# A change to a kernel

A Trainium2 kernel in raw Bass. Each change is traced through the code before it is run; then its result is given, and at the end why.

## The inputs

From the reference program:

~~~python
D_MODEL = 1024
BATCH = 1
SEQ = 1024
DEPTH = 2
GRID_W = 64
CTX_LEN = 256
CHUNK = 128
A_HEADS = 4
A_HEAD_DIM = 128
A_W = A_HEADS * A_HEAD_DIM
B_GROUPS = 4
B_GROUP_DIM = 128
B_W = B_GROUPS * B_GROUP_DIM
AB_IN = 3 * A_W + 2 * B_W
AB_OUT = A_W + B_W
C_HEADS = 16
C_KV_HEADS = 4
C_GROUP = C_HEADS // C_KV_HEADS
C_HEAD_DIM = 64
C_Q_W = C_HEADS * C_HEAD_DIM
C_KV_W = C_KV_HEADS * C_HEAD_DIM
C_IN = 2 * C_Q_W + 2 * C_KV_W
WINDOW = 128
Q_BLOCK = 128
ROPE_BASE = 10000.0
NORM_EPS = 1e-6
NEG_INF = -1e30
N_EVEN = (DEPTH + 1) // 2
N_ODD = DEPTH // 2
DEPTH_2 = 1
D_MIX = D_MODEL
ATTN_WIDTH = D_MIX // 2
HEAD_DIM = 64
N_HEADS = ATTN_WIDTH // HEAD_DIM
CONV_WIDTH = D_MIX - ATTN_WIDTH
CONV_GROUPS = CONV_WIDTH // HEAD_DIM
CONV_K = 31
D_IN = 3 * ATTN_WIDTH + N_HEADS + 2 * CONV_WIDTH
D_FF = int(math.ceil((8 * D_MODEL / 3) / 256) * 256)
N_MOD = 6
EPS = 1e-6
_drawn_inputs = setup_inputs
def setup_inputs(seed=0):
    out = dict(first_inputs(seed))
    for name, value in second_inputs(seed + 1).items():
        if name != "x":
            out[name + "_2"] = value
    return out
def setup_inputs(seed=0):
    import zlib
    import numpy as np
    out = dict(_drawn_inputs(seed))
    spreads = {}
    factors = {'ctx': 4.029,
     'norm_g': 7.674,
     'ada_b': 2.875,
     'v_norm_g': 8.0,
     'spatial_b': 8.0,
     'sink_logit': 8.0,
     'final_g': 2.745,
     'conv_b_2': 40.727,
     'conv_ln_g_2': 16.024,
     'conv_ln_b_2': 64.0,
     'mix_pre_g_2': 3.199,
     'mix_post_g_2': 10.475,
     'ffn_pre_g_2': 3.107,
     'ffn_post_g_2': 12.303,
     'ada_b_2': 3.614}
    for name, (base, spread) in spreads.items():
        noise = np.random.default_rng([zlib.crc32(name.encode()), seed]).standard_normal(out[name].shape)
        drawn = base * np.exp(spread * noise) if base else spread * noise
        out[name] = __import__('jax').numpy.asarray(drawn.astype(out[name].dtype))
    for name, factor in factors.items():
        out[name] = (out[name] * factor).astype(out[name].dtype)
    return out
~~~

## The kernel

This version passes the check below. Parts that the changes do not touch are left out, as marked.

~~~python
import math
from contextlib import ExitStack
import numpy as np
import concourse.bass as bass
from concourse import mybir
F32 = mybir.dt.float32
F32R = mybir.dt.float32r
ALU = mybir.AluOpType
ACT = mybir.ActivationFunctionType
AX = mybir.AxisListType
P = 128
D = 1024
KT = D // P
T = 1024
C = 256
HALF = 512
NB_T = T // P
EPS = 1e-6
NEG = -1e30
# ... lines 20 to 49 left out
def shape_tables():
# ... lines 51 to 55 left out
        both = np.concatenate([np.cos(ang) * s, -np.sin(ang) * s], axis=1)
# ... lines 57 to 60 left out
    both = np.concatenate([np.cos(ang) * s, -np.sin(ang) * s], axis=1)
# ... lines 62 to 71 left out
    left = np.where(m >= q, 0.0, -NEG)
# ... lines 73 to 81 left out
def plan():
# ... lines 83 to 87 left out
        tl.append(dict(kind=kind, name=name, layer=layer, group=group, part=part, ws=ws, kts=kts,
                       mid=mid, last=last, h=h, **kw))
# ... lines 90 to 92 left out
        tl.append(dict(kind=kind, name=name, **kw))
    def ada_beside(*vs):
        return [(v, k, x, slot("raw", ("ada", v, k, x), None)) for v in vs for k in range(KT) for x in range(2)]
    def adav(v, n, first=KT):
# ... lines 97 to 200 left out
    def ada_pool(v, half):
        tiles = [(v, k, x, slot("raw", ("ada", v, k, x), None)) for k in range(4 * half, 4 * half + 4) for x in range(2)]
# ... lines 203 to 319 left out
    def hidden(ch, p, w, last=True, **kw):
        lin(("fi", ch, p), "fi", ch, p, w, last=last, **kw)
    def hidden_out(ch, p, w, last=True, gs=(0, 1)):
# ... lines 323 to 340 left out
    def ada_half(half):
        tiles = [(11, k, x, slot("raw", ("ada", 11, k, x), None)) for k in range(4 * half, 4 * half + 4) for x in range(2)]
# ... lines 343 to 396 left out
def program(nc, a, marks, old):
    TL, SLOTS = plan()
    ctx = ExitStack()
    with ctx:
        slab = ctx.enter_context(nc.sbuf_tensor("slab", [P, 227328 // 4], F32))
        base = [None]
        def at(name, shape, dt, off):
            return nc.alloc_sbuf_tensor_at(name, [P] + shape, dt, offset=BASE + off)
        BASE = 1152
        HREG, WREG, XREG = 0, 81920, 122880
        MREG = 163840
        HXH, HXL = at("HXH", [KT, T], F32R, HREG), at("HXL", [KT, T], F32R, HREG + 32768)
        HCH, HCL = at("HCH", [KT, C], F32R, HREG + 65536), at("HCL", [KT, C], F32R, HREG + 73728)
# ... lines 410 to 420 left out
        def small(name, shape, dt=F32):
# ... lines 422 to 435 left out
        IDF, IDR, ONF = small("IDF", [P]), small("IDR", [P], F32R), small("ONF", [P])
        MOD = small("MOD", [12, 2, KT])
        MX, SU, RC = ([small(f"{n}{b}", [4]) for b in range(2)] for n in ("MX", "SU", "RC"))
# ... lines 439 to 445 left out
        EX = o[0]
# ... lines 447 to 469 left out
        KS, VS = at("KS", [4, T + C], F32R, XREG), at("VS", [10, 4, P], F32R, XREG + 20480)
# ... lines 471 to 474 left out
        PB = [at(f"PB{b}", [4, 642], F32, HREG + 16384 + 10272 * b) for b in range(2)]
        PTH, PTL = at("PTH", [5, HALF], F32R, HREG + 36928), at("PTL", [5, HALF], F32R, HREG + 47168)
# ... lines 477 to 482 stand in the diff
        CSUM, CRST = at("CSUM", [T], F32, M), at("CRST", [T], F32, M + 4096)
        CSQ = [at(f"CSQ{b}", [T], F32, M + 8192 + 4096 * b) for b in range(2)]
# ... lines 485 to 510 left out
        PS = ctx.enter_context(nc.psum_tensor("PS", [P, 8, HALF], F32))
# ... lines 512 to 524 left out
        def did(semaphore, *names, by=1):
            counts[semaphore.name] = counts.get(semaphore.name, 0) + by
            for n in names:
                marks[n] = (semaphore, counts[semaphore.name])
        def so_far(semaphore):
            return counts[semaphore.name]
        def upto(*name):
            return of(*name)[1]
        def of(*name):
            name = name[0] if len(name) == 1 else name
            if not old:
                return products_done, 1
            s, v = old[name]
            return semaphores[s.name], v
# ... lines 539 to 542 left out
        products_done, scalar_done = sem("products_done"), sem("scalar_done")
        vector_done, gpsimd_done = sem("vector_done"), sem("gpsimd_done")
# ... lines 545 to 561 left out
        rq_loaded, g_loaded, ot_stored, nb_loaded = (
            [sem(f"{n}{b}") for b in range(2)]
            for n in ("rq_loaded", "g_loaded", "ot_stored", "nb_loaded"))
        HOME = {e["name"]: e["home"] for e in TL if e.get("home")}
# ... lines 566 to 625 left out
        PV_LAG, OTT_AT, OTA_AT = {"c": 3, "f": 2}, {"c": 11, "f": 13}, {"c": 13, "f": 14}
        PT_RING = {"c": 5, "f": 8}
        def spread(which):
            steps = 32 if which == "c" else 16
            tiles = {}
            for z in range(steps):
                n = tcount(z + 1, which) - tcount(z, which)
                for x, u in enumerate(AT[which][n]):
                    tiles.setdefault(4 * z + u, []).append((z, x))
# ... lines 635 to 640 stand in the diff
            return max(TB[which][z, x] for x in range(tile_count(z, which)))
        def weights_of(z, i4):
            return (PB2E, PB2O)[z % 2][z // 2 % 2][i4]
        def step_at(u, at, steps):
            z = (u - at) // 4
            return z if (u - at) % 4 == 0 and 0 <= z < steps else None
# ... lines 647 to 686 left out
        cur, only = 0, None
# ... lines 688 to 728 left out
        def bank(name, b, n=HALF, p0=0, p1=P):
# ... lines 730 to 754 left out
        def x_rows(part, tb, n=1):
# ... lines 756 to 773 left out
        CO_STARTS = (131, 132)
# ... lines 775 to 779 left out
        def store_out(queue, part, tb, x, g=slice(0, 2)):
# ... lines 781 to 786 left out
        def _(sp):
            with nc.allow_non_contiguous_dma(reason="small parameters"):
                sp.dma_start(IDF[:, :], a["t_ident"]).then_inc(rows_loaded, 16)
# ... lines 790 to 824 left out
            def load_q(b):
                kv, hf = b // 2, b % 2
                if b < 2:
                    for j in range(4):
                        sp.wait_ge(q_stored[j], upto("qst", ("q", 1, "h1"), j))
                if b == 1:
                    sp.wait_ge(products_done, upto("job", ("g", 1, "h1")))
                if b >= 2:
                    sp.wait_ge(products_done, upto("sc", "c", 16 * (b - 1) - 1))
                for x in range(2):
                    for half in range(2):
                        src = QXD[x][64 * half:64 * half + 64, 2 * kv:2 * kv + 2, hf * HALF:(hf + 1) * HALF]
                        for o_ in (slice(0, 64), slice(64, P)):
                            sp.dma_start(QS[b % 2][x][o_, half:4:2, :].bitcast(F32), src).then_inc(rq_loaded[b % 2], 16)
                            did(rq_loaded[b % 2], ("rql", b), by=16)
# ... lines 840 to 846 stand in the diff
                    sp.wait_ge(vector_done, upto("XW", 1))
                    sp.wait_ge(products_done, upto("job", ("g", 1, "h1")))
                sp.dma_start(GT[b % 2][:, :, :],
                             GD[:, 2 * kv:2 * kv + 2, hf * HALF:(hf + 1) * HALF]).then_inc(g_loaded[b % 2], 16)
                did(g_loaded[b % 2], ("gl", b), by=16)
            def load_qk(hd):
# ... lines 853 to 861 left out
                for dst, src in ((QH2, QHD), (QL2, QLD), (KS2, None)):
                    for o_, kd in ((slice(0, 64), KHD), (slice(64, P), KLD)):
                        sp.dma_start(dst[b][o_, :].bitcast(F32), (kd if src is None else src)[own_, p_, :]).then_inc(qk_loaded[b], 16)
                        did(qk_loaded[b], ("qkl", hd), by=16)
            def load_nb(hd):
                if hd >= 2:
                    sp.wait_ge(vector_done, upto("mx", "f", 4 * (2 * (hd - 2) + 1) + 3))
# ... lines 869 to 898 left out
            def load_rows(n):
                if n == 1:
                    sp.wait_ge(products_done, upto("sc", "c", 111))
                else:
                    sp.wait_ge(vector_done, upto("mx", "f", 55))
                for pair in range(4 if n == 1 else 2):
                    if n == 1:
                        sp.wait_ge(ot_stored[0], upto("ost", "c", 2 * pair))
                    elif pair == 0:
                        sp.wait_ge(ot_stored[0], upto("ost", "f", 0))
                        sp.wait_ge(ot_stored[1], upto("ost", "f", 1))
                    else:
                        sp.wait_ge(ot_stored[0], upto("ost", "f", 2))
                        sp.wait_ge(ot_stored[1], upto("ost", "f", 3, 0))
# ... lines 913 to 934 stand in the diff
                if f == 8:
                    store_v()
# ... lines 937 to 944 left out
                    load_rows(2)
# ... lines 946 to 1010 left out
        def _(pool):
            g = nc.gpsimd
            def split(n):
                r, m = RPOS[n], HALF
                pool.wait_ge(raw_loaded[r], upto("raw", n))
                if SLOTS[n][1][:2] == ("b2", "f"):
# ... lines 1017 to 1019 left out
                    g.tensor_tensor(WFL[:, :], RAW[:, r, 0:8 * KT], WFH[:, :].bitcast(F32), ALU.subtract).then_inc(gpsimd_done, 1)
# ... lines 1021 to 1042 left out
                g.tensor_tensor(WL[:, sw, 0:m], raw_of(n)[:, 0:m], WH[:, sw, 0:m].bitcast(F32), ALU.subtract).then_inc(gpsimd_done, 1)
# ... lines 1044 to 1060 left out
            def ada_tile(v, k, x, n):
                acc, cond = ada_acc(v, None, x)[:, :], CS[:, k, 2:3] if v >= 6 else CS[:, k, 0:1]
                pool.wait_ge(raw_loaded[RPOS[n]], upto("raw", n))
                if k == 0:
                    g.tensor_scalar(acc, raw_of(n), cond, 0.0, ALU.mult, ALU.add).then_inc(gpsimd_done, 1)
                else:
                    pool.wait_ge(gpsimd_done, so_far(gpsimd_done))
                    tmp = ATMP[1 if v < 8 else 0 if v < 11 else 2][:, :]
                    g.tensor_scalar(tmp, raw_of(n), cond, 0.0, ALU.mult, ALU.add).then_inc(gpsimd_done, 1)
                    did(gpsimd_done, ("ada_product", v, k, x))
                    pool.wait_ge(gpsimd_done, upto("ada_product", v, k, x))
                    g.tensor_tensor(acc, tmp, acc, ALU.add).then_inc(gpsimd_done, 1)
                did(gpsimd_done, ("ada_acc", v, None, k, x), ("rawfree", n))
            def page_weights(e):
# ... lines 1075 to 1083 left out
                def low(pg, i):
# ... lines 1085 to 1088 left out
                    g.tensor_tensor(WL[:, unit_slot(u), :], src, WH[:, unit_slot(u), :].bitcast(F32), ALU.subtract).then_inc(gpsimd_done, 1)
# ... lines 1090 to 1115 left out
            for e in TL:
# ... lines 1117 to 1146 left out
                ahead = [x["ws"][-1] for x in TL[:TL.index(e)] if x.get("ws")]
# ... lines 1148 to 1153 left out
                left = list(e["ada"])
                if left:
                    done[0] = left[-1][-1] + 1
                if e["kind"] == "attc":
                    pool.wait_ge(products_done, upto("job", ("adac", 5, 1)))
                    pool.wait_ge(vector_done, upto("kr", ("q", 1, "h1"), 3))
                    pool.wait_ge(products_done, upto("job", ("g", 1, "h1")))
# ... lines 1161 to 1176 stand in the diff
                            n = (4 * (s % 2) + i4 + 1) * P
                            pool.wait_ge(vector_done, upto("rc", "f", 4 * s + i4))
                            x = weights_of(s, i4)[:, :]
                            g.tensor_scalar(x, x, RC[s % 2][:, i4:i4 + 1], 1.0, ALU.mult, ALU.mult).then_inc(gpsimd_done, 1)
                            did(gpsimd_done, ("P", "f", s, i4))
                            if left and i4 in (0, 3):
                                ada_tile(*left.pop(0))
            split_until(len(SLOTS))
        @block.tensor
        def _(pe):
            mm = nc.tensor.matmul
            def three(out, wh, wl, xh, xl, first, last, group=True):
                kw = {} if group else {"skip_group_check": True}
                mm(out, wh, xh, start=first, stop=False, **kw)
                mm(out, wh, xl, start=False, stop=False, **kw)
                return mm(out, wl, xh, start=False, stop=last, **kw)
            def stat(name, n, part):
# ... lines 1194 to 1198 left out
                mm(bank(name, 0, w), ONF[:, :], sum_of(n, part)[:, 0:w], start=True, stop=True).then_inc(products_done, 1)
                did(products_done, ("job", name))
                if n == 2:
# ... lines 1202 to 1204 left out
                    mm(bank(name, 1, w), EPSM[:, :], SUM2[part][:, 0:w], start=False, stop=True).then_inc(products_done, 1)
# ... lines 1206 to 1315 left out
            for e in TL:
# ... lines 1317 to 1477 left out
                elif kind == "dft":
                    for x, r in enumerate((e["odd"], e["odd"] + 2)):
                        for q in range(2):
                            for i in range(2):
# ... lines 1482 to 1485 left out
                                for cs in range(2):
                                    w_ = slice(cs * 256, cs * 256 + 256)
# ... lines 1488 to 1495 left out
                elif kind == "dftc":
                    pe.wait_ge(vector_done, upto("AB", 9))
                    hc = [x[:, :, :].rearrange("p k c -> p (k c)") for x in (HCH, HCL)]
                    for kt in range(2):
                        n = e["ws"][kt]
                        pe.wait_ge(gpsimd_done, upto("w", n))
                        for cs in range(2):
                            w_ = slice(cs * 256, cs * 256 + 256)
# ... lines 1504 to 1518 left out
                elif kind == "yrows":
                    ch, half = e["ch"], e["half"]
                    off = PARTS[part][0] + half * 256
                    for k in range(KT):
                        pe.wait_ge(vector_done, upto("yadd", ch - 1, k // 4, part))
                        for t2 in range(2):
                            mm(bank(name, 2 * t2 + k // 4)[:, (k % 4) * P:(k % 4 + 1) * P],
                               Y[:, k, off + t2 * P:off + (t2 + 1) * P], IDF[:, :], is_transpose=True, start=k % 4 == 0, stop=False, skip_group_check=True)
                    for t2 in range(2):
# ... lines 1528 to 1536 left out
                        did(products_done, ("rows", part, 2 * half + t2), ("job", name),
                            *[("used", n) for w_ in e["wout"] for n in w_ if half + t2 == 2])
                elif kind == "attc":
                    pe.wait_ge(*of("free", prev[name][0]))
                    pe.wait_ge(vector_done, upto("nsk"))
                    tiles = spread("c")
                    for u in range(max(tiles) + PV_LAG["c"] + 1):
                        s, h = u // 4, u % 4
                        if u == min(tiles):
                            pe.wait_ge(*of("free", prev[name][1]))
                        if s < 32:
                            kv, i = s // 8, s % 8
                            sb = 2 * (u % 2)
                            if u >= 2:
                                pe.wait_ge(vector_done, upto("mx", "c", u - 2))
                            pe.wait_ge(rq_loaded[(s // 4) % 2], upto("rql", s // 4))
                            q = slice((i % 4) * P, (i % 4 + 1) * P)
                            qh, ql = (QS[(s // 4) % 2][x][:, h, q] for x in range(2))
                            p0 = 1 if i in (0, 7) else 0
                            b0 = i - 1 if i > 0 else 0
                            nblk = 3 - p0
                            A_ = PS[:, sb, (1 + p0) * P:HALF]
                            kx = KS[:, kv, b0 * P:(b0 + nblk) * P]
                            mm(A_, qh, kx, start=True, stop=False, skip_group_check=True)
                            mm(A_, ql, kx, start=False, stop=True, skip_group_check=True)
                            B_ = PS[:, sb + 1, 0:256]
                            mm(B_, qh, KS[:, kv, T:T + C], start=True, stop=False)
                            ins = mm(B_, ql, KS[:, kv, T:T + C], start=False, stop=True)
                            hd = kv * 4 + h
                            if i == 0 or (h < 2 and i in (1, 7)):
                                sink = (PS[:, sb, p0 * P + 127:p0 * P + 128] if h < 2 else PS[:, sb + 1, 256:257])
# ... lines 1568 to 1600 stand in the diff
                    for u in range(max(tiles) + PV_LAG["f"] + 1):
                        s, i4 = u // 4, u % 4
                        if u == 6:
                            conv_sums(("cvar", "x"), 2)
                        if u == min(tiles) + PV_LAG["f"]:
                            pe.wait_ge(*of("free", prev[name][1]))
                        if s < 16:
# ... lines 1608 to 1613 left out
                            else:
                                pe.wait_ge(vector_done, upto("mx", "f", u - 2))
                            pe.wait_ge(qk_loaded[hd % 2], upto("qkl", hd))
                            q = slice(i * P, (i + 1) * P)
                            for b in range(G + 1):
                                w_ = min(n - b * HALF, HALF)
# ... lines 1620 to 1628 left out
                        for z, j in tiles.get(u - PV_LAG["f"], []):
                            tb, hd, G = TB["f"][z, j], z // 2, z % 2
                            c0 = max(0, j - 4 * G) * P
                            last = j == 4 * G + 3
# ... lines 1633 to 1636 left out
                            pe.wait_ge(vector_done, upto("ptl", "f", tb))
                            mm(PS[:, 6 + z % 2, c0:HALF], VS2[hd % 2][:, j, :], PT2H[:, tb % PT_RING["f"], c0:HALF],
                               start=j == 0, stop=False, skip_group_check=True)
                            mm(PS[:, 6 + z % 2, c0:HALF], VS2[hd % 2][:, j, :], PT2L[:, tb % PT_RING["f"], c0:HALF],
                               start=False, stop=last, skip_group_check=True).then_inc(products_done, 1)
                            did(products_done, ("pvt", "f", tb), *([("pv", "f", z)] if last else []))
                        for z, j in tiles.get(u, []):
                            tb = TB["f"][z, j]
                            if tb >= 2:
                                pe.wait_ge(vector_done, upto("ptl", "f", tb - 2))
# ... lines 1647 to 1652 left out
                        if u in WO_STARTS:
                            if u == 71:
                                pe.wait_ge(vector_done, upto("mx", "f", 63))
                            lin_step(next(x for x in TL if x["name"] == ("wo", 0, "h0")), *WO_STARTS[u])
        @block.scalar
        def _(act):
            A = nc.scalar.activation
            stg, outn = [0], []
            def high_q(name, j):
                act.wait_ge(vector_done, upto("kr", name, j))
                at_ = QLINS.index(name)
# ... lines 1664 to 1672 left out
                act.dma_start(QXD[x][:, group * 4 + j, off:off + w], SQ[x][j][:, :].bitcast(F32)).then_inc(q_stored[j], 16)
                did(q_stored[j], ("qst", name, j), by=16)
# ... lines 1675 to 1680 stand in the diff
                did(scalar_done, ("pth", "c", tb))
            def weights_high2(z, j):
                tb, c0 = TB["f"][z, j], max(0, j - 4 * (z % 2)) * P
                act.wait_ge(products_done, upto("tr", "f", tb))
                if tb >= PT_RING["f"]:
                    act.wait_ge(products_done, upto("pvt", "f", tb - PT_RING["f"]))
                A(PT2H[:, tb % PT_RING["f"], c0:HALF], PS[:, 4 + tb % 2, c0:HALF], ACT.Copy).then_inc(scalar_done, 1)
                did(scalar_done, ("pth", "f", tb))
            def pv_act(z):
                act.wait_ge(products_done, upto("pv", "c", z))
                if z:
                    act.wait_ge(vector_done, upto("ota", z - 1))
# ... lines 1693 to 1712 left out
            def conv_square(j):
                act.wait_ge(vector_done, upto("cc", j))
                if j >= 2:
                    act.wait_ge(vector_done, upto("csqr", 1))
# ... lines 1717 to 1723 stand in the diff
                did(ot_stored[b % 2], ("ost", "c", b), by=16)
            def store_low(name):
# ... lines 1726 to 1732 left out
            def split_home(group, off, j, lo):
                if group == "v2":
                    return VSD[off + j * P:off + (j + 1) * P, :, lo, :]
                return {"q2": (QHD, QLD), "k2": (KHD, KLD)}[group][lo][:, j, off:off + HALF]
# ... lines 1737 to 1749 left out
            for e in TL:
# ... lines 1751 to 1754 left out
                if kind == "params":
# ... lines 1756 to 1773 left out
                    A(IDR[:, :], IDF[:, :], ACT.Copy).then_inc(scalar_done, 1)
# ... lines 1775 to 1798 left out
                elif kind == "sum":
                    n = e["n"]
                    w = PARTS[part][1]
                    for i, k in enumerate(e.get("ks", range(KT))):
# ... lines 1803 to 1813 left out
                        first = name in HOME and k == 0
                        A(sum_of(n, part)[:, 0:w] if first else tm(name, i, w), src, ACT.Square).then_inc(scalar_done, 1)
# ... lines 1816 to 2146 left out
                elif kind in ("abfetch", "abload"):
# ... lines 2148 to 2165 left out
                    hh = HXH[:, n, :] if n < 8 else HCH[:, 4 * (n - 8):4 * (n - 7), :].rearrange("p k c -> p (k c)")
# ... lines 2167 to 2286 left out
                elif kind == "attc":
                    tiles = spread("c")
                    for u in range(4 * 31 + OTT_AT["c"] + 1):
# ... lines 2290 to 2297 left out
                        if s < 32:
                            i = s % 8
                            lo = (128 if i in (0, 7) else 0) + h // 2
                            x = PB[s % 2][:, h, lo:641 + h // 2]
                            act.wait_ge(vector_done, upto("mx", "c", u))
                            A(x, x, ACT.Exp, scale=-1.0, bias=MX[s % 2][:, h:h + 1],
                              accum_out=SU[s % 2][:, h:h + 1]).then_inc(scalar_done, 1)
# ... lines 2305 to 2310 left out
                elif kind == "attf":
                    tiles = spread("f")
                    for u in range(4 * 15 + OTT_AT["f"] + 1):
# ... lines 2314 to 2323 left out
                        if s < 16:
                            n = (4 * (s % 2) + i4 + 1) * P
                            x = weights_of(s, i4)[:, :]
                            act.wait_ge(vector_done, upto("mx", "f", u))
                            A(x, x, ACT.Exp, scale=-1.0, bias=MX[s % 2][:, i4:i4 + 1],
                              accum_out=SU[s % 2][:, i4:i4 + 1]).then_inc(scalar_done, 1)
# ... lines 2330 to 2355 left out
        def _(dve):
            v = nc.vector
            def rope(name, j, off, w, dst=None):
# ... lines 2359 to 2371 left out
                v.tensor_tensor(x if dst is None else dst, x, y, ALU.add).then_inc(vector_done, 1)
                did(vector_done, ("kr", name, j), ("tm", (name, 2 * j + 1)), *([("tm", (name, 2 * j))] if dst is not None else []))
            def low_q(name, j):
                dve.wait_ge(scalar_done, upto("sq", name, j, 0))
                v.tensor_tensor(SQ[1][j][:, :], RX[j][:, :], SQ[0][j][:, :].bitcast(F32), ALU.subtract).then_inc(vector_done, 1)
                did(vector_done, ("sq", name, j, 1))
            def pv_dve(z):
# ... lines 2379 to 2383 left out
                o_ = OT[b % 2][:, :, i * P:(i + 1) * P]
                v.tensor_tensor(o_[0:64], src[0:64, 0, :, :], OTT[0:64, :, :], ALU.add).then_inc(vector_done, 1)
# ... lines 2386 to 2393 stand in the diff
                    dve.wait_ge(g_loaded[b % 2], upto("gl", b))
                    v.tensor_tensor(OT[b % 2][:, :, :], OT[b % 2][:, :, :], GT[b % 2][:, :, :], ALU.mult).then_inc(vector_done, 1)
                    did(vector_done, ("og", b))
# ... lines 2397 to 2411 left out
            def low_rows(n, part, ks):
                b = 0 if part == "h0" else 1
                for k in ks:
                    if part == "h0" and n == 1:
                        dve.wait_ge(gpsimd_done, upto("ada_acc", 10, None, KT - 1, 1))
                        if k == 1:
                            dve.wait_ge(products_done, upto("pvt", "c", TB["c"][31, 1]))
                        if k > 1:
                            dve.wait_ge(products_done, upto("pv", "c", 31))
                    if part == "h0" and n == 2:
                        if k >= 4:
                            dve.wait_ge(products_done, upto("tr", "f", TB["f"][15, {7: 4, 6: 6, 5: 7, 4: 7}[k]]))
# ... lines 2424 to 2426 left out
                    v.tensor_tensor(hs(part, k, 1), rows_of(n, part, k), hs(part, k, 0).bitcast(F32), ALU.subtract).then_inc(vector_done, 1)
# ... lines 2428 to 2430 left out
            for e in TL:
# ... lines 2432 to 2450 left out
                elif kind == "small":
                    dve.wait_ge(scalar_done, upto("swh"))
                    dve.wait_ge(scalar_done, upto("smallh"))
                    v.tensor_tensor(SWL[:, :, :].rearrange("p h q -> p (h q)"), bank(name, 0),
                                        SWH[:, :, :].rearrange("p h q -> p (h q)").bitcast(F32), ALU.subtract).then_inc(vector_done, 1)
                    did(vector_done, ("free", name))
                    v.tensor_tensor(CHL[:, :], CHRAW[:, :], CHH[:, :].bitcast(F32), ALU.subtract).then_inc(vector_done, 1)
                    did(vector_done, "small_split")
                elif kind == "adav":
                    vv, n = e["v"], e["n"]
                    for k in e["ks"]:
                        for x in range(2):
                            w_ = e["ws"][k]
                            dve.wait_ge(raw_loaded[RPOS[w_]], upto("raw", w_))
# ... lines 2465 to 2533 left out
                elif kind in ("stat", "statpost"):
# ... lines 2535 to 2538 left out
                    v.reciprocal(rstd_of(n, part, w), r_[:, 0:w]).then_inc(vector_done, 1)
                    did(vector_done, ("rstd", n, part))
                    dve.wait_ge(vector_done, so_far(vector_done))
                elif kind == "apply":
# ... lines 2543 to 2552 left out
                    def lo(i):
                        k = ks[i]
                        dve.wait_ge(scalar_done, upto("hi", n, part, k))
                        v.scalar_tensor_tensor(hs(part, k, 1), tm(name, i, w), shift(n, part, k), hs(part, k, 0).bitcast(F32),
                                               ALU.add, ALU.subtract).then_inc(vector_done, 1)
# ... lines 2558 to 2761 left out
                elif kind == "abload":
                    n = e["a"]
                    hl = HXL[:, n, :] if n < 8 else HCL[:, 4 * (n - 8):4 * (n - 7), :].rearrange("p k c -> p (k c)")
                    hh = HXH[:, n, :] if n < 8 else HCH[:, 4 * (n - 8):4 * (n - 7), :].rearrange("p k c -> p (k c)")
# ... lines 2766 to 2833 left out
                elif kind == "pages":
# ... lines 2835 to 2845 left out
                    def hidden_low(pg, p):
# ... lines 2847 to 2850 left out
                        v.tensor_tensor(AHL[:, x, c0:c0 + HALF], tm(name, t), AHH[:, x, c0:c0 + HALF].bitcast(F32),
                                        ALU.subtract).then_inc(vector_done, 1)
# ... lines 2853 to 2900 left out
                elif kind == "yrows":
                    for t2 in range(2):
# ... lines 2903 to 2915 left out
                        v.reciprocal(r, r).then_inc(vector_done, 1)
# ... lines 2917 to 2986 left out
                elif kind == "flog":
                    FA, FB, FC = (x[0:8, :] for x in FL)
                    dve.wait_ge(scalar_done, upto("fln"))
                    v.tensor_tensor(FC, FC, FB, ALU.subtract).then_inc(vector_done, 1)
# ... lines 2991 to 2996 left out
                elif kind == "cmean":
                    dve.wait_ge(scalar_done, upto("cmu"))
                    for j in range(4):
                        v.tensor_tensor(CA[:, j, :], CA[:, j, :], CRST[:, :], ALU.subtract).then_inc(vector_done, 1)
# ... lines 3001 to 3012 left out
                elif kind == "attc":
                    dve.wait_ge(masks_loaded, upto("masksm"))
                    tiles = spread("c")
# ... lines 3016 to 3025 stand in the diff
                            low(z, ti)
                        z = step_at(u, OTA_AT["c"], 32)
                        if z is not None:
                            pv_dve(z)
                        if s < 32:
                            i = s % 8
                            lo, x = (128 if i in (0, 7) else 0), h // 2
                            mask = {0: MK0, 7: MK7}.get(i, MKM)
                            src = PS[:, 2 * (u % 2):2 * (u % 2) + 2, :].rearrange("p b n -> p (b n)")[:, 127 + lo + x:768 + x]
                            dve.wait_ge(products_done, upto("sc", "c", u))
                            if s >= 2:
                                dve.wait_ge(products_done, upto("tr", "c", last_tile(s - 2, "c")))
                            v.tensor_tensor_reduce(out=PB[s % 2][:, h, lo + x:641 + x], in0=src, in1=mask[:, x:641 - lo + x],
# ... lines 3039 to 3051 stand in the diff
                            low_rows(1, "h0", CO_LOW[u])
                elif kind == "attf":
                    tiles = spread("f")
                    def low2(z, j):
                        tb, c0 = TB["f"][z, j], max(0, j - 4 * (z % 2)) * P
                        w_ = tb % PT_RING["f"]
# ... lines 3058 to 3061 left out
                        dve.wait_ge(scalar_done, upto("pth", "f", tb))
                        v.tensor_tensor(PT2L[:, w_, c0:HALF], PS[:, 4 + tb % 2, c0:HALF],
                                        PT2H[:, w_, c0:HALF].bitcast(F32), ALU.subtract).then_inc(vector_done, 1)
                        did(vector_done, ("ptl", "f", tb))
                    for u in range(4 * 15 + OTA_AT["f"] + 1):
# ... lines 3067 to 3081 left out
                        if 1 <= u <= 64:
                            y, b, hh = u - 1, (u - 1) // 4 % 2, (u - 1) % 4
                            dve.wait_ge(scalar_done, upto("exp", "f", y))
                            if y >= 8:
                                dve.wait_ge(gpsimd_done, upto("P", "f", y // 4 - 2, hh))
                            v.reciprocal(RC[b][:, hh:hh + 1], SU[b][:, hh:hh + 1]).then_inc(vector_done, 1)
# ... lines 3088 to 3097 left out
                        if u in CONV_TAIL[0:4]:
                            x = CRST[:, CONV_TAIL.index(u) * 256:(CONV_TAIL.index(u) + 1) * 256]
                            v.reciprocal(x, x).then_inc(vector_done, 1)
# ... lines 3101 to 3128 left out
~~~

## The check

Each version is built for the chip and then run in the instruction-level simulator with its race detector on. The run must end, and the outputs must be finite and agree with the reference within bounds. A version can fail by a data race, a semaphore race, a deadlock, NaN or inf, wrong values, a read of memory that it has not written, or a refusal by the build. The simulator fills memory that was never written with NaN and refuses most reads of bytes that still belong to an earlier tile. The race detector takes semaphore waits and drains, with what follows from them, as order. Queue order serves between TensorE's matmuls and transposes, except in the row-tile case below; on another engine it does not order a compute instruction's write after an earlier compute instruction's read, whatever the distance. It also counts as data races, when nothing orders them, two engines on one PSUM bank and 32-partition quadrant, reads included; two matmuls from different row tiles of one tiling mode into one bank and quadrant; and two Pool instructions in which different Q7 cores both read or both write the same 16 partitions, the cores being counted from each operand's start partition. A wait on an engine's compute instruction covers its earlier compute instructions. Most reads of SBUF or PSUM bytes last written under another tensor's name are refused, padding included.

## Change 1, to the kernel above

~~~diff
--- before.py
+++ after.py
@@ -477,6 +477,8 @@
         OT = [at(f"OT{b}", [2, HALF], F32, M + 8192 + 4096 * b) for b in range(2)]
         GT = [at(f"GT{b}", [2, HALF], F32, M + 16384 + 4096 * b) for b in range(2)]
         OTT = at("OTT", [2, P], F32, M + 24576)
+        PTF = [at(f"PTF{b}", [HALF], F32, EX + 4096 + 2048 * b) for b in range(4)]
+        RCB = [at(f"RCB{b}", [4, 64], F32, EX + 12288 + 1024 * b) for b in range(2)]
         MKM, MK0, MK7 = at("MKM", [642], F32, M + 25600), at("MK0", [514], F32, M + 28192), at("MK7", [514], F32, M + 30272)
         SINK = at("SINK", [16], F32, M + 32352)
         U = at("U", [4, T + TAPS - 1], F32, M)
@@ -635,6 +637,19 @@
             return tiles
         TILES = {w: [x for u, xs in sorted(spread(w).items()) for x in xs] for w in "cf"}
         TB = {w: {x: n for n, x in enumerate(TILES[w])} for w in "cf"}
+        POOL_C = ()
+        C_LAG = {x: 4 if x[1] in POOL_C else PV_LAG["c"] for x in TILES["c"]}
+        SPREAD_C, PRODUCTS_C = spread("c"), {}
+        for u0, xs_ in sorted(SPREAD_C.items()):
+            for x in xs_:
+                PRODUCTS_C.setdefault(u0 + C_LAG[x], []).append(x)
+        FIRST_C, LAST_C = {}, {}
+        for u0 in sorted(PRODUCTS_C):
+            for x in PRODUCTS_C[u0]:
+                FIRST_C.setdefault(x[0], x)
+                LAST_C[x[0]] = x
+        ADA_AT = [u0 for u0 in range(4, 124) if u0 % 4 == 0 or (u0 % 4 == 3 and u0 // 4 % 5 < 3)][:48]
+        SCALE_AT, GATE_AT = 10, 15
         def tile_count(z, which):
             return tcount(z + 1, which) - tcount(z, which)
         def last_tile(z, which):
@@ -840,7 +855,7 @@
             def load_g(b):
                 kv, hf = b // 2, b % 2
                 if b >= 2:
-                    sp.wait_ge(vector_done, upto("og", b - 2))
+                    sp.wait_ge(*of("og", b - 2))
                 else:
                     for j in range(3):
                         sp.wait_ge(*of("tm", (("g", 1, "h1"), 1 + j)))
@@ -913,22 +928,27 @@
                     sp.dma_start(LR[0][:, 2 * pair:2 * pair + 2, :],
                                  OD[:, 2 * pair:2 * pair + 2, 0:HALF]).then_inc(rows_back[pair], 16)
                     did(rows_back[pair], ("lr", n, "h0", pair), by=16)
+            ATT_LOADS = {}
+            for b in range(2, 8):
+                c = next((x for x in range(4, 48) if ADA_AT[x - 4] >= 16 * b - 14), 48)
+                ATT_LOADS.setdefault(c, []).append(b)
             def beside(n):
                 c, f = n - first_ada(8), n - first_wo
                 if n == RSLOTS:
                     load_small()
                 if c == -8:
                     load_q(0)
-                if 0 <= c <= 48 and c % 8 == 0:
-                    if c // 8 < 6:
-                        load_g(c // 8)
-                    else:
-                        load_q(7)
-                        load_g(6)
-                        load_g(7)
-                        load_rows(1)
-                if 0 <= c < 48 and c % 8 == 4:
-                    load_q(c // 8 + 1)
+                if c == 0:
+                    load_g(0)
+                    load_g(1)
+                if c == 4:
+                    load_q(1)
+                for b in range(2, 8):
+                    if c in ATT_LOADS and b in ATT_LOADS[c]:
+                        load_g(b)
+                        load_q(b)
+                if c == 48:
+                    load_rows(1)
                 if f == 0:
                     load_qk(0)
                     load_nb(0)
@@ -1161,16 +1181,42 @@
                 else:
                     pool.wait_ge(cum_stored, upto("cumst"))
                 if e["kind"] == "attc":
-                    for s in range(32):
-                        i = s % 8
-                        lo = 129 if i in (0, 7) else 1
-                        for h in range(4):
-                            pool.wait_ge(vector_done, upto("rc", "c", 4 * s + h))
-                            x = PB[s % 2][:, h, lo:641]
-                            g.tensor_scalar(x, x, RC[s % 2][:, h:h + 1], 1.0, ALU.mult, ALU.mult).then_inc(gpsimd_done, 1)
-                            did(gpsimd_done, ("P", "c", s, h))
-                            if left and s + h and h in (3, 0):
-                                ada_tile(*left.pop(0))
+                    def split_tile(z, ti):
+                        tb = TB["c"][z, ti]
+                        w_ = tb % PT_RING["c"]
+                        pool.wait_ge(scalar_done, upto("ptf", z, ti))
+                        if tb >= PT_RING["c"]:
+                            pool.wait_ge(products_done, upto("pvt", "c", tb - PT_RING["c"]))
+                        g.tensor_scalar(PTH[:, w_, :], PTF[z % 4][:, :], 1.0, 0.0, ALU.mult, ALU.add).then_inc(gpsimd_done, 1)
+                        did(gpsimd_done, ("pth", "c", tb))
+                        pool.wait_ge(gpsimd_done, upto("pth", "c", tb))
+                        g.tensor_tensor(PTL[:, w_, :], PTF[z % 4][:, :], PTH[:, w_, :].bitcast(F32), ALU.subtract).then_inc(gpsimd_done, 1)
+                        did(gpsimd_done, ("ptl", "c", tb), ("ptf_free", z))
+                    def spread_reciprocals(z):
+                        pool.wait_ge(vector_done, upto("rc", "c", z))
+                        if z >= 2:
+                            pool.wait_ge(products_done, upto("rb", z - 2))
+                        g.tensor_scalar(RCB[z % 2][:, :, :], RC[z % 2][:, :].unsqueeze(2).broadcast_to([P, 4, 64]), 1.0, 1.0,
+                                        ALU.mult, ALU.mult).then_inc(gpsimd_done, 1)
+                        did(gpsimd_done, ("rcb", z))
+                    for u in range(4 * 31 + 9):
+                        z = step_at(u, 5, 32)
+                        if z is not None:
+                            spread_reciprocals(z)
+                        for z, ti in SPREAD_C.get(u - 1, []):
+                            if ti in POOL_C:
+                                split_tile(z, ti)
+                        z = step_at(u, GATE_AT, 32)
+                        if z is not None and z % 4 == 3:
+                            b = z // 4
+                            pool.wait_ge(vector_done, upto("ota", z))
+                            pool.wait_ge(vector_done, upto("gr", z))
+                            g.tensor_tensor(OT[b % 2][:, :, :], OT[b % 2][:, :, :], GT[b % 2][:, :, :], ALU.mult).then_inc(gpsimd_done, 1)
+                            did(gpsimd_done, ("og", b))
+                        if u in ADA_AT:
+                            if u >= 8:
+                                pool.wait_ge(vector_done, upto("mx", "c", u - 4))
+                            ada_tile(*left[ADA_AT.index(u)])
                 else:
                     for s in range(16):
                         for i4 in range(4):
@@ -1568,33 +1614,45 @@
                                 ins = mm(sink, ONF[0:1, :], NSK[0:1, hd:hd + 1], start=True, stop=True)
                             ins.then_inc(products_done, 1)
                             did(products_done, ("sc", "c", u))
-                        for z, ti in tiles.get(u - PV_LAG["c"], []):
+                        for z, ti in PRODUCTS_C.get(u, []):
                             tb, p_ = TB["c"][z, ti], key_blocks(z)[ti]
                             kv, i = z // 8, z % 8
                             blk = 8 + p_ - 3 if p_ >= 3 else (p_ - 1 if i == 0 else 5 + p_ if i == 7 else i - 1 + p_)
-                            last = ti == tile_count(z, "c") - 1
-                            if ti == 0 and z >= 2:
+                            first, last = FIRST_C[z] == (z, ti), LAST_C[z] == (z, ti)
+                            if first and z >= 2:
                                 pe.wait_ge(vector_done, upto("pvfree", "c", z - 2))
-                            pe.wait_ge(vector_done, upto("ptl", "c", tb))
-                            mm(PS[:, 6 + z % 2, :], VS[:, blk, kv, :], PTH[:, tb % PT_RING["c"], :], start=ti == 0, stop=False)
+                            pe.wait_ge(*of("ptl", "c", tb))
+                            mm(PS[:, 6 + z % 2, :], VS[:, blk, kv, :], PTH[:, tb % PT_RING["c"], :], start=first, stop=False)
                             mm(PS[:, 6 + z % 2, :], VS[:, blk, kv, :], PTL[:, tb % PT_RING["c"], :], start=False,
                                stop=last).then_inc(products_done, 1)
                             did(products_done, ("pvt", "c", tb), *([("pv", "c", z)] if last else []))
                         for z, ti in tiles.get(u, []):
                             tb, p_ = TB["c"][z, ti], key_blocks(z)[ti]
                             if tb >= 2:
-                                pe.wait_ge(vector_done, upto("ptl", "c", tb - 2))
+                                pe.wait_ge(*of("turned", "c", tb - 2))
                             for hh in range(4):
-                                pe.wait_ge(gpsimd_done, upto("P", "c", z, hh))
+                                pe.wait_ge(scalar_done, upto("exp", "c", 4 * z + hh))
                                 ins = nc.tensor.transpose(PS[:, 4 + tb % 2, hh * P:(hh + 1) * P],
                                                           PB[z % 2][:, hh, 1 + p_ * P:1 + (p_ + 1) * P], IDF[:, :])
                             ins.then_inc(products_done, 1)
                             did(products_done, ("tr", "c", tb))
+                        z = 31 if u == 130 else step_at(u, 8, 31)
+                        if z is not None:
+                            if z:
+                                pe.wait_ge(vector_done, upto("gr", z - 1))
+                            pe.wait_ge(gpsimd_done, upto("rcb", z))
+                            for r in range(2):
+                                ins = nc.tensor.transpose(PS[:, 2 * r + 1, 384:HALF],
+                                                          RCB[z % 2][:, 2 * r:2 * r + 2, :].rearrange("p h d -> p (h d)"), IDF[:, :])
+                            ins.then_inc(products_done, 1)
+                            did(products_done, ("rb", z))
                         if u in CO_STARTS:
                             if u == CO_STARTS[0]:
                                 pe.wait_ge(vector_done, upto("mx", "c", 127))
+                            else:
+                                pe.wait_ge(vector_done, upto("gr", 31))
                             lin_step(next(x for x in TL if x["name"] == ("co", 0, "h0")), 0,
-                                     (0, 1) if u == CO_STARTS[0] else (2, 3))
+                                     (0, 2) if u == CO_STARTS[0] else (1, 3))
                 elif kind == "attf":
                     pe.wait_ge(scalar_done, upto("masks2"))
                     tiles = spread("f")
@@ -1675,6 +1733,12 @@
             def weights_high(z, ti):
                 tb = TB["c"][z, ti]
                 act.wait_ge(products_done, upto("tr", "c", tb))
+                if ti in POOL_C:
+                    if z >= 4:
+                        act.wait_ge(gpsimd_done, upto("ptf_free", z - 4))
+                    A(PTF[z % 4][:, :], PS[:, 4 + tb % 2, :], ACT.Copy).then_inc(scalar_done, 1)
+                    did(scalar_done, ("ptf", z, ti), ("turned", "c", tb))
+                    return
                 if tb >= PT_RING["c"]:
                     act.wait_ge(products_done, upto("pvt", "c", tb - PT_RING["c"]))
                 A(PTH[:, tb % PT_RING["c"], :], PS[:, 4 + tb % 2, :], ACT.Copy).then_inc(scalar_done, 1)
@@ -1717,7 +1781,7 @@
                 A(CSQ[j % 2][:, :], CA[:, j, :], ACT.Square).then_inc(scalar_done, 1)
                 did(scalar_done, ("csq", j))
             def store_o(act, b):
-                act.wait_ge(vector_done, upto("og", b))
+                act.wait_ge(*of("og", b))
                 kv, hf = b // 2, b % 2
                 act.dma_start(OD[:, 2 * kv:2 * kv + 2, hf * HALF:(hf + 1) * HALF],
                               OT[b % 2][:, :, :]).then_inc(ot_stored[b % 2], 16)
@@ -2386,8 +2450,6 @@
                 did(vector_done, ("ota", z))
                 v.tensor_tensor(o_[64:P], src[64:P, 1, :, :], OTT[64:P, :, :], ALU.add).then_inc(vector_done, 1)
                 did(vector_done, ("ota", z), ("pvfree", "c", z), ("free", "attc"))
-                if i == 3 and b < 7:
-                    gated(b)
             def gated(b):
                 if True:
                     dve.wait_ge(vector_done, so_far(vector_done))
@@ -3016,10 +3078,12 @@
                     def low(z, ti):
                         tb = TB["c"][z, ti]
                         w_ = tb % PT_RING["c"]
+                        if ti in POOL_C:
+                            return
                         dve.wait_ge(scalar_done, upto("pth", "c", tb))
                         v.tensor_tensor(PTL[:, w_, :], PS[:, 4 + tb % 2, :], PTH[:, w_, :].bitcast(F32),
                                         ALU.subtract).then_inc(vector_done, 1)
-                        did(vector_done, ("ptl", "c", tb))
+                        did(vector_done, ("ptl", "c", tb), ("turned", "c", tb))
                     for u in range(4 * 31 + OTA_AT["c"] + 1):
                         s, h = u // 4, u % 4
                         for z, ti in tiles.get(u - 1, [])[:1]:
@@ -3039,13 +3103,21 @@
                                                    scale=1.0, scalar=3e38, op0=ALU.add, op1=ALU.min,
                                                    accum_out=MX[s % 2][:, h:h + 1]).then_inc(vector_done, 1)
                             did(vector_done, ("mx", "c", u))
-                        if 1 <= u <= 128:
-                            y, b, hh = u - 1, (u - 1) // 4 % 2, (u - 1) % 4
-                            dve.wait_ge(scalar_done, upto("exp", "c", y))
-                            if y >= 8:
-                                dve.wait_ge(gpsimd_done, upto("P", "c", y // 4 - 2, hh))
-                            v.reciprocal(RC[b][:, hh:hh + 1], SU[b][:, hh:hh + 1]).then_inc(vector_done, 1)
-                            did(vector_done, ("rc", "c", y))
+                        z = step_at(u, 5, 32)
+                        if z is not None:
+                            dve.wait_ge(scalar_done, upto("exp", "c", 4 * z + 3))
+                            if z >= 2:
+                                dve.wait_ge(gpsimd_done, upto("rcb", z - 2))
+                            v.reciprocal(RC[z % 2][:, :], SU[z % 2][:, :]).then_inc(vector_done, 1)
+                            did(vector_done, ("rc", "c", z))
+                        z = 31 if u == 131 else step_at(u, SCALE_AT, 31)
+                        if z is not None:
+                            b = z // 4
+                            dve.wait_ge(products_done, upto("rb", z))
+                            dve.wait_ge(g_loaded[b % 2], upto("gl", b))
+                            x = GT[b % 2][:, :, z % 4 * P:(z % 4 + 1) * P]
+                            v.tensor_tensor(x, PS[:, 1:4:2, 384:HALF], x, ALU.mult).then_inc(vector_done, 1)
+                            did(vector_done, ("gr", z))
                         for z, ti in tiles.get(u - 1, [])[1:]:
                             low(z, ti)
                         if u in CO_LOW:
~~~

### Trace

1. Hunks in order.
- `PTF`, `RCB[b]` added at `EX + 4096`, `EX + 12288`; RCB is 1024 bytes each.
- Tables: `POOL_C = ()`, `PRODUCTS_C`, `FIRST_C`/`LAST_C`, `ADA_AT`, `SCALE_AT` 10, `GATE_AT` 15.
- `load_g`, `store_o`: wait through `of("og")`.
- `beside`: new issue points of `load_g`/`load_q` through `ATT_LOADS`.
- Pool: scaling of PB removed; RCB broadcast of RC, gating `OT*GT` (mark "og"), paced `ada_tile`.
- PE: transposes of PB wait on "exp"; RCB transposed into banks 1 and 3, columns 384:512 ("rb"); `lin_step` groups (0,2), (1,3).
- ACT: branch for `POOL_C`.
- DVE: `gated` call removed, "turned" mark, one reciprocal per step, GT slice multiplied by PSUM ("gr").

2. `POOL_C` is empty, so `split_tile` and PTF are dead and every `C_LAG` is 3. `PRODUCTS_C.get(u)` equals the old `tiles.get(u - 3)`. "turned" is set with "ptl" on the same DVE instruction. These hunks change nothing.

3. `ADA_AT`: multiples of 4 from 4 to 120 give 30; values 4s+3 with s in 1..30 and s%5<3 give 18; total 48, indices 0..47. List: 4,7,8,11,12,16,20,23,24,27,28,31,32,36,40,43,44,47,48,51,52,56,60,63,64,67,68,71,72,76,80,83,84,... Thresholds 16b-14: b=2, 18, index 6, c=10; b=3, 34, index 13, c=17; b=4, 50, index 19, c=23; b=5, 66, index 25, c=29; b=6, 82, index 31, c=35; b=7, 98, value 100, index 38, c=42. All six loads are issued.

4. Deadlock through SP? At c=10, `load_g(2)` waits "og" 0 (Pool, u=27, z=3). Before it Pool needs ada tiles at u=4..24, indices 0..8, slots below c=10; the tile at u=27 follows the gate. `load_q(2)` waits sc 15 and is needed at u=32. "og" 0 needs "ota" 3 (DVE u=25), "gr" 3 (u=22), and Pool's own wait mx 20, none needing block 2. For b=7, c=42: "og" 5 at u=107 needs tiles up to u=104, index 40, below 42; q(6) and g(6) came at c=35. For b=3: "og" 1 at u=43 needs index 14 < 17. Whether the raw load of slot c precedes `beside` is in lines left out; the margin covers both orders. No cycle.

5. RC/RCB chain. DVE at u=4z+5 waits exp 4z+3 and "rcb" z-2 before writing `RC[z % 2]`. Pool waits "rc" z and "rb" z-2 before writing RCB. PE waits "rcb" z at u=4z+8. Overwrite of `SU[z%2]` by exp 4z+8 waits mx 4z+8, issued after the reciprocal at u=4z+5, so covered. PE at 4z+8 waits "gr" z-1, DVE u=4z+6, which needs mx up to 4z+6 and "rb" z-1: earlier. RCB's bytes at `EX + 12288` cannot be compared with other EX tenants; those lines are left out. The chain is ordered.

6. PB without Pool. The transpose reads `1 + p_*P` onward after exp 4z+hh; exp range for h≥2 starts at `lo+1`, ends 642; for h<2 covers lo:641. All read columns covered. Rewrite by DVE waits "tr" of step s-2, which itself followed exp. Closed.

7. The banks of "rb". Scores use `sb = 2*(u%2)`: even u writes banks 0,1, odd u banks 2,3. DVE's reduce for u reads `PS[:, 2*(u%2):2*(u%2)+2]` columns up to 768+x, so bank 1 or 3, columns 0..256. The Trainium skill, "PSUM — Partial Sum Buffer", states that two engines on one bank and quadrant collide even at disjoint columns; the check counts it as a race.
Trip z=0, u=8: PE order is scores 8 (after `wait mx u-2` = mx 6), increment "sc" 8, products, PB transposes, then `transpose(PS[:, 1, 384:512])` and `PS[:, 3, 384:512]`. DVE reads banks 0,1 in mx 8, waiting only on "sc" 8 and "tr" of `last_tile(0)`; it reads banks 2,3 in mx 7. Is either ordered against the rb transposes?
Before: PE would need a `vector_done` wait covering mx 8 (bank 1) and mx 7 (bank 3). PE's waits at u=8: mx 6; "ptl" of tiles from u=5, issued by DVE at u=6; "turned" tb-2; "rcb" 0, behind rc 0 (u=5) and Pool's mx waits of at most u-4; "exp" 4z'+hh of the tiles transposed at u, which imply mx of that index. With exp 4z'+3 needed at PE step u, and mx 4z'+3 needing sc 4z'+3 ≤ u.
Bank 1 needs mx 8. Exp waits for a step z'=2 tile would need sc 11, issued later than u=8, so z' ≤ 1 and at most mx 7 is implied. "turned" tb-2: the `low` for tiles of step u' is issued at DVE u'+1, the first before the reduce, the rest after it. A `low` after mx 8 belongs to tiles of u'=7 in position [1:], or later tiles. With five tiles per step over four u's, tb-2 can be the second tile of u=7 only if u=8 holds two tiles as well, or u=7 holds a pair (a,b) and u=8 holds c,d: d waits b. Five tiles over four positions give one pair per step unless `AT` clusters them; `AT` is left out.

8. Step 7 must also consider `AT` values that place the rb after such a wait on every trip. The edge steps (i=0,7) have four tiles, the others five. For d to wait on b in every period needs two pairs at adjacent u's, four tiles, possible for clustering such as 2,2,1. The alternative order, mx 8 after rb: DVE's wait before mx 8 is "tr" `last_tile(0)`, incremented before rb in PE order if it lies at u ≤ 8; if it lay at u ≥ 9, PE scores 9 need mx 7 only, and rb at u=8 would be covered! mx 4s waits `last_tile(s-2)`: for u=4z+8, s=z+2, last tile of step z. If that tile sits at u=4z+9, PE reaches it needing mx 4z+7 only, and mx 4z+8 follows rb z. At 4z+10 it would deadlock. Timing: `OTT_AT` 11 and loop bounds help: `max(tiles)+PV_LAG+1` must include `CO_STARTS` 132, so max(tiles) ≥ 129 = 124+5. Passing code waits `pvt TB[31,1]`. `pv_act` at 4z+11 needs pv z at last+3 ≤ about 4z+11 or 12, so last offset ≤ 8 or 9. The special case `u == 130` for z=31 (offset 6) instead of 132 shows the loop ends near 132 or that CO takes the banks. Step 31 has four tiles; offsets 5..8 give max 132, or less. An offset of 9 is not established by printed lines.

9. The "gr" read: DVE at u=4z+10 reads banks 1,3 after mx 4z+10. PE writes bank 3 in scores 4z+11, waiting only mx 4z+9, and bank 1 in scores 4z+12, waiting mx 4z+10, both issued before "gr" z. Order before: DVE waited sc 4z+10 only. Order after: PE's scores 4z+11 would need "gr" z itself or a later DVE mark. PE waits at u=4z+10: "turned" tb-2 for tiles there, "ptl" of tiles from 4z+7. A `low` issued after "gr" at DVE u=4z+10 is a second tile of u'=4z+9; it is tb-2 only for a second tile at 4z+10. That is the same double-pair pattern but at another phase (9,10) than step 7 needs (7≡11, 8≡12) plus mx 7; five tiles, or four on edge steps, cannot supply pairs at all these phases. Without it, scores 4z+11 into bank 3 and the "gr" read of bank 3 are unordered, first at z=0: sc 11 against gr 0.

10. Remaining. GT: "og" waits "gr" z and "ota" z, covering earlier ones; reload waits "og" b-2. Pool operands are SBUF only; "gr" has one PSUM input. Transposed RCB puts head 2r on partitions 0..63, 2r+1 on 64..127, plausible against OT. The tail waits mx 127 and "gr" 31 guard the CO banks.

11. Weighing. No deadlock or build refusal appears. The printed waits leave PE writes and DVE reads on banks 1 and 3 unordered, both at rb and at "gr" against scores 4z+11. Forecast: PSUM bank race, from the first attention steps.

Verdict before the run: it fails with a data race (chance of passing: 10 in 100).

### Result

The version failed with a data race.

~~~text
PsumBankConflict: PSUM bank conflict (core 0): PE WRITE(PS) and the earlier DVE READ(PS) both use PSUM bank 1, partitions 0-31, and nothing orders them: the earlier instruction is DVE instruction #609 and engine PE is only synchronized with DVE instructions through #605.
Prior Instruction I-25402 : DVE TENSOR_TENSOR_REDUCE_ADD_MIN wait:S[products_done]>=318 out=[dt.float32@PB0_172_set:[[2568, 128], [1, 641]], dt.float32@MX0_98_set:[[4, 128], [1, 1]]] in=[dt.float32@PS_set+127:[[4096, 128], [1, 641]], dt.float32@MKM_187_set:[[642, 128], [1, 641]], 300000000000000000000000000000000000000, 1] isa_opcode=174 verify=True op_name=TENSOR_TENSOR_REDUCE_ADD_MIN rd1_en=True subdim=0 shape=CustomDveShape.TTSS imm2=0.0 row=1 perf_max=0 stateful=False 
Current Instruction I-9787 :  PE Matmult wait:S[gpsimd_done]>=423 out=[dt.float32@PS_set+896:[[4096, 128], [1, 128]]] in=[dt.float32@IDF_94_set:[[128, 128], [1, 128]], dt.float32@RCB0_185_set:[[256, 128], [1, 128]]] start_tensor_calc=True stop_tensor_calc=True is_transpose=True tile_size=(128, 128) tile_position=(0, 0) 
~~~

## Trying a fix

Step 7 found it: DVE #609, reading `PS_set+127` into `PB0`, is mx 8. The PE transpose of `RCB0` waits only for `gpsimd_done` 423, with DVE known through #605. Moving it before scores 8 needs mx 7. Step 9's read is mended with a gr wait.

~~~diff
--- before.py
+++ after.py
@@ -1591,4 +1591,15 @@
                         if u == min(tiles):
                             pe.wait_ge(*of("free", prev[name][1]))
+                        z = 31 if u == 130 else step_at(u, 8, 31)
+                        if z is not None:
+                            pe.wait_ge(vector_done, upto("mx", "c", min(u - 1, 127)))
+                            if z:
+                                pe.wait_ge(vector_done, upto("gr", z - 1))
+                            pe.wait_ge(gpsimd_done, upto("rcb", z))
+                            for r in range(2):
+                                ins = nc.tensor.transpose(PS[:, 2 * r + 1, 384:HALF],
+                                                          RCB[z % 2][:, 2 * r:2 * r + 2, :].rearrange("p h d -> p (h d)"), IDF[:, :])
+                            ins.then_inc(products_done, 1)
+                            did(products_done, ("rb", z))
                         if s < 32:
                             kv, i = s // 8, s % 8
@@ -1596,4 +1607,6 @@
                             if u >= 2:
                                 pe.wait_ge(vector_done, upto("mx", "c", u - 2))
+                            if u >= 11 and u % 4 == 3:
+                                pe.wait_ge(vector_done, upto("gr", s - 2))
                             pe.wait_ge(rq_loaded[(s // 4) % 2], upto("rql", s // 4))
                             q = slice((i % 4) * P, (i % 4 + 1) * P)
@@ -1637,14 +1650,4 @@
                             ins.then_inc(products_done, 1)
                             did(products_done, ("tr", "c", tb))
-                        z = 31 if u == 130 else step_at(u, 8, 31)
-                        if z is not None:
-                            if z:
-                                pe.wait_ge(vector_done, upto("gr", z - 1))
-                            pe.wait_ge(gpsimd_done, upto("rcb", z))
-                            for r in range(2):
-                                ins = nc.tensor.transpose(PS[:, 2 * r + 1, 384:HALF],
-                                                          RCB[z % 2][:, 2 * r:2 * r + 2, :].rearrange("p h d -> p (h d)"), IDF[:, :])
-                            ins.then_inc(products_done, 1)
-                            did(products_done, ("rb", z))
                         if u in CO_STARTS:
                             if u == CO_STARTS[0]:
~~~

Reads through mx 4z+7 precede the moved transposes, and mx 4z+8 follows them through its score wait. Scores 4z+11 follow gr z, so both banks are ordered. Neither wait needs a later PE step: mx 4z+7 needs tiles of step z-1 only, gr z needs rb z and sc 4z+10. Left-out lines on the `EX` space, the `GT` loads and the tail around `CO_STARTS` could still hide a fault, so a pass is likely but not sure. Chance of passing: 72 in 100.

The patched version passed the check.

The run confirms the two order fixes only together; the patched version was not run on a chip. It cures the fault but gives up overlap: scores 4z+8 now follow mx 4z+7. The cause's "is mx 8" is a likely reading: other even z fit too. The forecast's "needs tiles of step z-1 only" holds for its "tr" wait, not for the earlier `low` calls in DVE's queue. Its remarks on left-out lines were guesses.

## Why change 1 failed

Two engines on one PSUM bank and quadrant need an order even at disjoint columns. The rule comes from the check and from the Trainium skill, "PSUM — Partial Sum Buffer", which gives an error status and mostly wrong data in the colliding reads, so outputs on a chip would be at risk too. Before the change, `upto("mx", "c", u - 2)` and DVE's wait on "sc" fenced the score and sink writes.

The trace in hindsight. Step 7 decided it: at z=0, u=8 it set the bank 1 transpose against mx 8, the pair the message likely names. The "only if" of step 7, the two pairs that step 8 says are needed and the "only" of step 9 are too strict: with three tiles in one trip and one in the next, that one also waits on the second of the three. Steps 7 to 9 leaned on left-out lines: `AT`, the tile counts per step and the timing of `pv_act` were inferred. The message settles step 8's doubt for the trip it reports: neither a "turned" wait nor the "tr" wait on `last_tile` orders the pair. Step 9's race of "gr" against scores 4z+11 was not reached by the failing run; the patched version adds a wait there, which no run tested alone. Step 11 named both races without ranking the transpose first.

To carry over. When an engine gets a new access, read or write, to a PSUM bank and quadrant that another engine also uses, find what orders it after that engine's earlier accesses there and what orders that engine's next access after it. Free columns give no protection within a bank and quadrant.
